# A change to a kernel

A Trainium2 kernel in Tile. Each change is traced through the code before it is run; then its result is given, and at the end why.

## The inputs

From the reference program:

~~~python
D_MODEL = 1024
BATCH = 1
SEQ = 256
DEPTH = 1
CHUNK = 64
N_HEADS_A = 4
HEAD_DIM_A = 64
WIDTH_A = N_HEADS_A * 2 * HEAD_DIM_A
Q_BLOCK = 128
N_HEADS_B = 8
HEAD_DIM_B = 64
WIDTH_B = N_HEADS_B * HEAD_DIM_B
N_PREV_CHUNKS = 8
REL_CLIP = 128
IN_COLS = 3 * WIDTH_A + 3 * WIDTH_B + 2 * D_MODEL
N_EXPERTS = 32
TOP_K = 4
D_FF = 1024
SWIGLU_ALPHA = 1.702
SWIGLU_LIMIT = 7.0
EXPERT_BLOCK = 128
DEEPNORM_ALPHA = (2 * DEPTH) ** 0.25
DEEPNORM_BETA = (8 * DEPTH) ** -0.25
LN_EPS = 1e-5
kernel_name = "hybrid_diffattn_chunkband_moe_deepnorm"
_drawn_inputs = setup_inputs
def setup_inputs(seed: int = 0) -> dict:
    key = jax.random.key(seed)
    ks = jax.random.split(key, 24)
    L, D, E, F = DEPTH, D_MODEL, N_EXPERTS, D_FF
    nrm = lambda k, shape: jax.random.normal(k, shape, jnp.float32)
    col_scale = np.ones((IN_COLS,), np.float32)
    col_scale[2 * WIDTH_A:3 * WIDTH_A] = DEEPNORM_BETA
    col_scale[3 * WIDTH_A + 2 * WIDTH_B:3 * WIDTH_A + 3 * WIDTH_B] = DEEPNORM_BETA
    return {
        "x": nrm(ks[0], (BATCH, SEQ, D)),
        "ln_in_g": 1.0 + 0.05 * nrm(ks[1], (D,)),
        "ln_in_b": 0.02 * nrm(ks[2], (D,)),
        "w_in": nrm(ks[3], (L, D, IN_COLS)) * (D ** -0.5) * jnp.asarray(col_scale),
        "b_gate": 0.02 * nrm(ks[4], (L, 2 * D)),
        "lambda_q1": 0.1 * nrm(ks[5], (L, HEAD_DIM_A)),
        "lambda_k1": 0.1 * nrm(ks[6], (L, HEAD_DIM_A)),
        "lambda_q2": 0.1 * nrm(ks[7], (L, HEAD_DIM_A)),
        "lambda_k2": 0.1 * nrm(ks[8], (L, HEAD_DIM_A)),
        "subln_w": 1.0 + 0.05 * nrm(ks[9], (L, 2 * HEAD_DIM_A)),
        "rel_bias": 0.1 * nrm(ks[10], (L, N_HEADS_B, 2 * REL_CLIP + 1)),
        "w_branch_a": nrm(ks[11], (L, WIDTH_A, D)) * (WIDTH_A ** -0.5) * DEEPNORM_BETA,
        "w_branch_b": nrm(ks[12], (L, WIDTH_B, D)) * (WIDTH_B ** -0.5) * DEEPNORM_BETA,
        "w_out": nrm(ks[13], (L, D, D)) * (D ** -0.5) * DEEPNORM_BETA,
        "ln1_g": 1.0 + 0.05 * nrm(ks[14], (L, D)),
        "ln1_b": 0.02 * nrm(ks[15], (L, D)),
        "w_router": nrm(ks[16], (L, D, E)) * (D ** -0.5),
        "b_router": 0.01 * nrm(ks[17], (L, E)),
        "w_exp_in": nrm(ks[18], (L, E, D, 2 * F)) * (D ** -0.5) * DEEPNORM_BETA,
        "b_exp_in": 0.01 * nrm(ks[19], (L, E, 2 * F)),
        "w_exp_out": nrm(ks[20], (L, E, F, D)) * (F ** -0.5) * DEEPNORM_BETA,
        "b_exp_out": 0.01 * nrm(ks[21], (L, E, D)),
        "ln2_g": 1.0 + 0.05 * nrm(ks[22], (L, D)),
        "ln2_b": 0.02 * nrm(ks[23], (L, D)),
    }
def setup_inputs(seed=0):
    import zlib
    import numpy as np
    out = dict(_drawn_inputs(seed))
    spreads = {}
    factors = {'b_gate': 8.0,
     'lambda_q1': 200.0,
     'lambda_k1': 4.376,
     'lambda_q2': 5.276,
     'lambda_k2': 7.898,
     'subln_w': 5.985,
     'rel_bias': 8.0,
     'w_branch_b': 3.266,
     'b_router': 21.388,
     'b_exp_in': 26.34,
     'b_exp_out': 8.0,
     'ln2_b': 2.913}
    for name, (base, spread) in spreads.items():
        noise = np.random.default_rng([zlib.crc32(name.encode()), seed]).standard_normal(out[name].shape)
        drawn = base * np.exp(spread * noise) if base else spread * noise
        out[name] = __import__('jax').numpy.asarray(drawn.astype(out[name].dtype))
    for name, factor in factors.items():
        out[name] = (out[name] * factor).astype(out[name].dtype)
    return out
~~~

## The kernel

This version passes the check below. Parts that the changes do not touch are left out, as marked.

~~~python
import math
from contextlib import ExitStack
import concourse.bass as bass
import concourse.tile as tile
from concourse import mybir
from concourse.masks import make_identity
from concourse._compat import with_exitstack
F32 = mybir.dt.float32
F32R = mybir.dt.float32r
BF16 = mybir.dt.bfloat16
I32 = mybir.dt.int32
AF = mybir.ActivationFunctionType
ALU = mybir.AluOpType
AX = mybir.AxisListType
ET = mybir.EngineType
PSUM = bass.MemoryType.PSUM
DRAM = bass.MemoryType.DRAM
P = 128
D = 1024
S = 256
NT = S // P
KC = D // P
HA = 4
HB = 8
DH = 64
NE = 32
FF = 1024
CAP = 64
REL = 128
LN_EPS = 1e-5
ALPHA = 2.0 ** 0.25
LAM_INIT = 0.8 - 0.6 * math.exp(-0.3 * 0)
SW_ALPHA = 1.702
SW_LIMIT = 7.0
NEG = -1e30
# ... lines 36 to 43 left out
):
    nc = tc.nc
    V, A, G, T = nc.vector, nc.scalar, nc.gpsimd, nc.tensor
    const = ctx.enter_context(tc.tile_pool(name="const", bufs=1))
    ring_a = ctx.enter_context(tc.tile_pool(name="ring_a", bufs=5))
    dram = ctx.enter_context(tc.tile_pool(name="dram", bufs=1, space=DRAM))
    es_late, es_heads, es_early = ExitStack(), ExitStack(), ExitStack()
    keep = ctx.enter_context(tc.tile_pool(name="keep", bufs=1))
    late = es_late.enter_context(tc.tile_pool(name="late", bufs=1, side="right"))
    heads = es_heads.enter_context(tc.tile_pool(name="heads", bufs=1, side="right"))
    early = es_early.enter_context(tc.tile_pool(name="early", bufs=1, side="right"))
    ps = ctx.enter_context(tc.tile_pool(name="ps", bufs=1, space=PSUM))
    n_bank = dict.fromkeys(("sc", "po", "mm", "tr"), 0)
    def bank(shape, name, tag):
        n_bank[tag] += 1
        return ps.tile(shape, F32, name=name, tag=f"{tag}{n_bank[tag] % 2}")
    def wslot(pool, name):
        return pool.tile([P, 4096], F32, name=name, tag="w")
    n_turn = [0]
    def turn_by_turn(shape, name):
        n_turn[0] += 1
        return keep.tile(shape, F32, name=name, tag=f"f{n_turn[0] % 4}")
    def row_on_all(v, n=D):
        return bass.AP(tensor=v.tensor, offset=v.offset, ap=[[0, P], [1, n]])
    w_in_v = w_in[0].rearrange("(k p) c -> p k c", p=P)
    def load_w_in(c, parts=1):
        w = wslot(ring_a, f"win{c}").rearrange("p (k c) -> p k c", k=KC)
        n = KC // parts
        for k in range(0, KC, n):
            nc.sync.dma_start(w[:, k:k + n, :], w_in_v[:, k:k + n, c * 512:(c + 1) * 512])
        return w
    def evac(i, dst, src):
        if i % 2:
            A.copy(dst, src)
            return None
        return V.tensor_copy(dst, src)
    pows = []
    def rsqrt_eps(pool, var, shape, name):
        ve = pool.tile(shape, F32, name=f"{name}_ve", tag="rs_ve", bufs=2)
        V.tensor_scalar(ve, var, LN_EPS, None, op0=ALU.add)
        r = pool.tile(shape, F32, name=f"{name}_r", tag="rs_r", bufs=2)
        pows.append(G.tensor_tensor(r, ve, nhalf[:, :shape[1]], op=ALU.pow))
        return r
    def ln_stats(halves, name, done=0):
        st = const.tile([P, 2, 6], F32, name=f"{name}_st", tag="ln_st", bufs=2)
        for j in range(2):
            V.bn_stats(st[:, j, :], halves[j])
        mv = const.tile([P, 2], F32, name=f"{name}_mv", tag="ln_mv", bufs=2)
        V.bn_aggr(mv, st)
        return mv[:, 0:1], rsqrt_eps(const, mv[:, 1:2], [P, 1], name)
    def ln_apply(halves, mu, r, g, b, dst):
        for j in range(2):
            c = slice(j * 512, (j + 1) * 512)
            V.scalar_tensor_tensor(dst[:, c], halves[j], mu, g[j], op0=ALU.subtract, op1=ALU.mult)
        for j in range(2):
            c = slice(j * 512, (j + 1) * 512)
            last = V.scalar_tensor_tensor(dst[:, c], dst[:, c], r, b[j], op0=ALU.mult, op1=ALU.add)
        return last
    def two(ap):
        return [ap[:, j * 512:(j + 1) * 512] for j in range(2)]
    def split(hi, lo, src):
        A.copy(hi, src)
        return V.tensor_tensor(lo, src, hi, op=ALU.subtract)
    W_TAGS = (late, ("w_hi", 4), ("w_lo", 4))
    A_TAGS = (heads, ("oaT0", 1), ("oaT1", 1))
    B_TAGS = (heads, ("obT0", 1), ("obT1", 1))
    F_TAGS = (keep, ("f0", 1), ("f1", 1))
    def split_w(src, name, tags=W_TAGS, eng=V):
        got = []
        n = src.shape[1]
        step = n // 2 if tags is W_TAGS else n
        for k in range(0, n, step):
            part = src[:, k:k + step, :]
            hi, lo = [tags[0].tile(list(part.shape), F32R, name=f"{name}_{k}_{i}", tag=t, bufs=bufs)
                      for i, (t, bufs) in enumerate(tags[1:])]
            A.copy(hi, part)
            (eng[k // step % len(eng)] if isinstance(eng, tuple) else eng).tensor_tensor(lo, part, hi, op=ALU.subtract)
            got += [(hi[:, i, :], lo[:, i, :]) for i in range(step)]
        return got
    def mm3(dst, a, b, first, last):
        T.matmul(dst, a[0], b[0], start=first, stop=False)
        T.matmul(dst, a[0], b[1], start=False, stop=False)
        return T.matmul(dst, a[1], b[0], start=False, stop=last)
    ident = const.tile([P, P], F32, name="ident")
    nhalf = const.tile([P, 8], F32, name="nhalf")
    ones_row = const.tile([1, P], F32, name="ones_row")
    hr = [[keep.tile([P, 512], F32, name=f"hr{t}{j}", tag=f"t{2 * t + j}") for j in range(2)] for t in range(NT)]
    va = early.tile([P, NT, 512], F32, name="va")
    def stay_warm(n, tag="tr1"):
        pw = ps.tile([P, P], F32, name="warm", tag=tag)
        for _ in range(n):
            T.matmul(pw, ident, ident, start=True, stop=True)
# ... lines 136 to 138 left out
    gb_in = early.tile([4, 512], F32, name="gb_in", tag="obs")
# ... lines 140 to 144 left out
    rb = early.tile([HB, 2 * REL + 1], F32, name="rb")
    bg_row = early.tile([16, P], F32, name="bg_row")
    subw = early.tile([P, 1], F32, name="subw")
    lamv = early.tile([1, 4, DH], F32, name="lamv")
    wr = early.tile([P, KC, NE], F32, name="wr")
    br = early.tile([1, NE], F32, name="br")
    gb1 = early.tile([2 * KC, P], F32, name="gb1")
    be_f = early.tile([P, 512], F32, name="be_f", tag="be_f")
# ... lines 153 to 159 left out
    gb2 = const.tile([16, P], F32, name="gb2")
# ... lines 161 to 169 left out
    A.activation(ones_row, ones_row, AF.Exp, scale=0.0)
    stay_warm(8)
    sel = late.tile([4, 4, P], F32R, name="sel", tag="hT_lo")
    V.tensor_copy(sel, ident[0:4, 0:4, None].to_broadcast([4, 4, P]))
    gbs = [late.tile([4, 512], F32R, name=f"gbs{i}", tag=f"mg{i}") for i in range(2)]
# ... lines 175 to 181 left out
    hT = (const.tile([P, KC, S], F32R, name="hT_hi", tag="h1"), late.tile([P, KC, S], F32R, name="hT_lo", tag="hT_lo"))
    stats = [ln_stats(two(xt[0]), "ln0_0")]
    def centre(t, j):
        c = slice(j * 512, (j + 1) * 512)
        V.scalar_tensor_tensor(hr[t][j], xt[t][:, c], stats[t][0], gb[0][j], op0=ALU.subtract, op1=ALU.mult)
    def finish(t, j):
        V.scalar_tensor_tensor(hr[t][j], hr[t][j], stats[t][1], gb[1][j], op0=ALU.mult, op1=ALU.add)
    def turn(t, kk):
        pt = bank([P, 4, P], f"ht{t}_{kk}", "tr")
        for j in range(4):
            T.transpose(pt[:, j, :], hr[t][kk][:, j * P:(j + 1) * P], ident)
        hi, lo_ = [h[:, kk * 4:kk * 4 + 4, t * P:(t + 1) * P] for h in hT]
        A.copy(hi, pt)
        return lambda: V.tensor_tensor(lo_, pt, hi, op=ALU.subtract)
    pm_va = [bank([P, 512], f"pR2_{t}", "mm") for t in range(NT)]
    ws = {}
    def rows_part(t, k2):
        for a, b in ((0, 0), (1, 0), (0, 1)):
            for k in range(k2, k2 + 2):
                T.matmul(pm_va[t], hT[a][:, k, t * P:(t + 1) * P], ws[k2][k % 2][b],
                         start=(k == 0 and a == 0 and b == 0), stop=(k == KC - 1 and b == 1))
    def split_va(k2, tags, eng):
        ws[k2] = split_w(w_va[:, k2:k2 + 2, :], f"w2_{k2}", tags, eng)
# ... lines 205 to 228 left out
    qa = early.tile([P, HA, S], F32, name="qa")
    ka = early.tile([P, HA, S], F32, name="ka")
    def first_split(u):
        w, c = ((w_qa, 0), (w_ka, 1))[u // 4]
        return split_w(w[:, :, u % 4 * P:(u % 4 + 1) * P], f"w{c}_{u % 4}", (A_TAGS, B_TAGS, W_TAGS, W_TAGS)[u % 4])
    def first_mm(u, ws):
        if u % 2 == 0:
            pm_first.append(bank([P, 2, S], f"pT{u // 4}_{u}", "mm"))
        for k in range(KC):
            mm3(pm_first[-1][:, u % 2, :], ws[k], [h[:, k, :] for h in hT], k == 0, k == KC - 1)
        if u % 2:
            evac(u // 2, (qa, ka)[u // 4][:, u % 4 - 1:u % 4 + 1, :], pm_first[-1])
# ... lines 241 to 250 left out
    bg = const.tile([P, 16], F32, name="bg")
    sub08 = const.tile([P, 1], F32, name="sub08")
    nlam = const.tile([P, 1], F32, name="nlam")
    g1p = early.tile([P, 2 * KC], F32, name="g1p")
    wrg = const.tile([P, KC, NE], F32, name="wrg")
    rows = const.tile([P, 2, NE], F32, name="rows")
    ext = early.tile([HB, 384], F32, name="ext")
# ... lines 258 to 260 left out
    lp = early.tile([1, 2, DH], F32, name="lp")
    V.tensor_tensor(lp, lamv[:, 0::2, :], lamv[:, 1::2, :], op=ALU.mult)
    ls = early.tile([1, 2], F32, name="ls")
    V.tensor_reduce(ls, lp, axis=AX.X, op=ALU.add)
    le = early.tile([1, 2], F32, name="le")
    A.activation(le, ls, AF.Exp)
    l1 = early.tile([1, 1], F32, name="l1")
    V.tensor_tensor(l1, le[:, 0:1], le[:, 1:2], op=ALU.subtract)
    l2 = early.tile([1, 1], F32, name="l2")
    V.tensor_scalar(l2, l1, LAM_INIT, -1.0, op0=ALU.add, op1=ALU.mult)
    def small_1():
        pt = bank([P, 16 + 2 * KC + 1], "small", "tr")
        T.transpose(pt[:, 0:16], bg_row, ident[0:16, 0:16])
        T.transpose(pt[:, 16:16 + 2 * KC], gb1, ident[0:2 * KC, 0:2 * KC])
        T.matmul(pt[:, 16 + 2 * KC:], ones_row, l2, start=True, stop=True)
        V.tensor_copy(bg, pt[:, 0:16])
        V.tensor_copy(g1p, pt[:, 16:16 + 2 * KC])
        V.tensor_copy(nlam, pt[:, 16 + 2 * KC:])
    row = early.tile([1, 2, NE], F32, name="row")
    def small_2():
        V.tensor_tensor(wrg, wr, g1p[:, 0:KC, None].to_broadcast([P, KC, NE]), op=ALU.mult)
        pt = bank([1, 2, NE], "rows_ps", "tr")
        for i in range(2):
            for k in range(KC):
                T.matmul(pt[:, i, :], g1p[:, i * KC + k:i * KC + k + 1], wr[:, k, :],
                         start=(k == 0), stop=(k == KC - 1))
        V.tensor_scalar(row[:, 0, :], pt[:, 0, :], -1.0, None, op0=ALU.mult)
        V.tensor_tensor(row[:, 1, :], pt[:, 1, :], br, op=ALU.add)
    def small_3():
        pt = bank([P, 2, NE], "rows_all", "tr")
        T.matmul(pt, ones_row, row, start=True, stop=True)
        V.tensor_copy(rows, pt)
    ltri = const.tile([P, P], BF16, name="ltri")
    ones_b = const.tile([P, P], BF16, name="ones_b")
    ones_f = early.tile([P, P], F32, name="ones_f", tag="osq")
# ... lines 296 to 303 left out
    bias_a = early.tile([P, HA, S], F32, name="bias_a")
# ... lines 305 to 307 left out
    ext_d = dram.tile([HB, 384], F32, name="ext_d")
    bias_b = early.tile([P, HB, S], F32, name="bias_b")
# ... lines 310 to 319 left out
    W_COLS = (3, 4, 5, 9, 6, 7, 8)
    w_of, split_of, pm_of = {}, {}, {}
    def load_next():
        c = W_COLS[len(w_of)]
        w_of[c] = load_w_in(c)
    def prep(u):
        c, i = W_COLS[u // 4], u % 4
        src = w_of[c][:, 2 * i:2 * i + 2, :] if c == 5 else w_of[c][:, :, i * P:(i + 1) * P]
        split_of[u] = split_w(src, f"w{c}_{i}", eng=(V, G) if u in ON_POOL else V)
        if i == 3 and len(w_of) < len(W_COLS):
            load_next()
# ... lines 331 to 358 left out
    def lazily(pool, shape, name, tag, dt=F32):
        got = []
        def get():
            if not got:
                got.append(pool.tile(shape, dt, name=name, tag=tag))
            return got[0]
        return get
# ... lines 366 to 369 left out
    def gates(i):
        return gate_tiles[i]()
    oaT = [heads.tile([P, HA, S], F32R, name=f"oaT{i}", tag=f"oaT{i}") for i in range(2)]
    obT = [lazily(heads, [P, 4, S], f"obT{i}", f"obT{i}", F32R) for i in range(2)]
    class Probabilities:
        def __init__(self, name, t, bias):
            self.name, self.t, self.n, self.bias = name, t, (t + 1) * P, bias
            self.mx = early.tile([P, 2, 4], F32, name=f"{name}_mx{t}", tag="mx", bufs=2)
            self.sm = early.tile([P, 2, 4], F32, name=f"{name}_sm{t}", tag="sm", bufs=2)
            self.pr, self.pm = None, {}
        def multiply(self, qT, kT, j0, hb, kind):
            t, n = self.t, self.n
            pm = [bank([P, hb, n], f"{self.name}_s{t}_{j0}_{c}", kind) for c in range(2)]
            for j in range(hb):
                for c in range(2):
                    T.matmul(pm[c][:, j, :], qT[c * 64:c * 64 + 64, j0 + j, t * P:(t + 1) * P],
                             kT[c * 64:c * 64 + 64, j0 + j, 0:n], start=True, stop=True)
            self.pm[j0] = pm
# ... lines 388 to 401 left out
        def exps(self, j0, hb):
            for c in range(2):
                for j in range(j0, j0 + hb):
                    A.activation(self.pr[c][:, j, :], self.pr[c][:, j, :], AF.Exp, bias=self.mx[:, c, j:j + 1],
                                 accum_out=self.sm[:, c, j:j + 1])
        def sums(self):
            self.rs = early.tile([P, 2, 4], F32, name=f"{self.name}_rs{self.t}", tag="rsum", bufs=2)
            V.reciprocal(self.rs, self.sm)
    n_T = [0]
    def transposed(src, name, by=None):
        m = len(src)
        n_T[0] += 1
        dst = late.tile([P, m, P], F32, name=name, tag=f"mg{n_T[0] % 2}")
        for i in range(0, m, 4):
            pt = bank([P, 4, P], f"{name}_ps{i}", "tr")
            for j in range(4):
                T.transpose(pt[:, j, :], src[i + j], ident)
            evac(1 if m == 4 else i // 4, dst[:, i:i + 4, :], pt)
        return [dst[:, i, :] for i in range(m)]
# ... lines 421 to 423 left out
    aT, o_a, pT = {}, {}, {0: [], 1: []}
    def differences(t):
        p = pa[t]
        p.sums()
        rl = early.tile([P, 4], F32, name=f"rl{t}", tag="rl", bufs=2)
        V.tensor_scalar(rl, p.rs[:, 1, :], nlam, None, op0=ALU.mult)
        for h in range(HA):
            V.tensor_scalar(p.pr[1][:, h, :], p.pr[1][:, h, :], rl[:, h:h + 1], None, op0=ALU.mult)
        for h in range(HA):
            V.scalar_tensor_tensor(p.pr[0][:, h, :], p.pr[0][:, h, :], p.rs[:, 0, h:h + 1], p.pr[1][:, h, :],
                                   op0=ALU.mult, op1=ALU.add)
    def turn_a(t):
        aT[t] = transposed([pa[t].pr[0][:, h, kc * P:(kc + 1) * P] for kc in range(t + 1) for h in range(HA)], f"aT{t}")
    def values_a(t):
# ... lines 438 to 442 left out
        o = early.tile([P, HA, P], F32, name=f"oas{t}", tag="oas")
        sq = early.tile([P, P], F32, name=f"osq{t}", tag="osq")
        ss = early.tile([P, HA], F32, name=f"oss{t}", tag="oss", bufs=2)
# ... lines 446 to 448 left out
        ms = early.tile([P, HA], F32, name=f"oms{t}", tag="oms", bufs=2)
        V.tensor_scalar(ms, ss, 1.0 / P, None, op0=ALU.mult)
        o_a[t] = o, rsqrt_eps(early, ms, [P, HA], f"rms{t}")
    def norm_a(t):
        o, r = o_a[t]
        V.tensor_tensor(o, o, r[:, :, None].to_broadcast([P, HA, P]), op=ALU.mult)
    def finish_a(t):
        o, r = o_a[t]
        pt = bank([P, HA, P], f"oaT_ps{t}", "tr")
        for h in range(HA):
            T.transpose(pt[:, h, :], o[:, h, :], ident)
        full = early.tile([P, HA, P], F32, name=f"oaf{t}", tag="oas")
        V.tensor_scalar(full, pt, sub08, None, op0=ALU.mult)
        A.copy(oaT[0][:, :, t * P:(t + 1) * P], full)
        G.tensor_tensor(oaT[1][:, :, t * P:(t + 1) * P], full, oaT[0][:, :, t * P:(t + 1) * P], op=ALU.subtract)
    be_rest = [be_f]
    def split_be(i):
        be_p = early.tile([P, 512], BF16, name=f"be_p{i}", tag="be_p", bufs=3)
        G.tensor_copy(be_p, be_rest[i])
        G.dma_start(be_d[i], be_p)
        if i < 2:
            be_n = early.tile([P, 512], F32, name=f"be_f{i}", tag=("obs", "be_f")[i])
            G.tensor_tensor(be_n, be_rest[i], be_p, op=ALU.subtract)
            be_rest.append(be_n)
    def turn_b(t, n):
        pT[t] += transposed([pb[t].pr[c][:, j, n * P:(n + 1) * P] for j in range(4) for c in range(2)], f"bT{t}_{n}")
    def divide_b(t):
        p = pb[t]
        p.sums()
        for c in range(2):
            G.tensor_tensor(p.pr[c], p.pr[c], p.rs[:, c, :, None].to_broadcast([P, 4, p.n]), op=ALU.mult)
    def values_b(t):
        po = bank([P, 4, P], f"ob{t}", "po")
        for j in range(4):
            for kc in range(t + 1):
                for c in range(2):
                    h = 2 * j + c
                    T.matmul(po[c * 64:c * 64 + 64, j, :], vb()[:, kc, h * DH:(h + 1) * DH], pT[t][kc * 8 + h],
                             start=(kc == 0), stop=(kc == t))
        split(obT[0]()[:, :, t * P:(t + 1) * P], obT[1]()[:, :, t * P:(t + 1) * P], po)
    def new_b():
        pb.extend(Probabilities("b", t, lambda c, j0, hb, o: bias_v[:, c, j0:j0 + hb, S - 1 - o::-1]) for t in range(NT))
    be_d = dram.tile([3, P, 512], BF16, name="be_d")
    ON_POOL = range(5, 10)
# ... lines 493 to 517 left out
    for _ in range(5):
# ... lines 519 to 539 left out
    obT = [o() for o in obT]
    def load_rows(src, rows, name, ring):
        w = wslot(ring, name).rearrange("p (k c) -> p k c", k=4)
        nc.sync.dma_start(w, src[rows:rows + 512, :].rearrange("(k p) c -> p k c", p=P))
        return w
    wba = load_rows(w_branch_a[0], 0, "wba", ring_a)
    wbb = load_rows(w_branch_b[0], 0, "wbb", ring_a)
    mid = ctx.enter_context(tc.tile_pool(name="mid", bufs=1))
    ring_b = ctx.enter_context(tc.tile_pool(name="ring_b", bufs=2))
    wo = [load_rows(w_out[0], i * 512, f"wo{i}", ring_a) for i in range(2)]
    g1_b = [mid.tile([P, 512], F32, name=f"g1_{n}", tag=f"t{4 + n}") for n in range(2)]
    b1_b = [mid.tile([P, 512], F32, name=f"b1_{n}", tag=f"t{6 + n}") for n in range(2)]
# ... lines 552 to 554 left out
    mgT_lo = late.tile([P, KC, S], F32R, name="mgT_lo", tag="hT_lo")
    mgT = ([late.tile([P, 4, S], F32R, name=f"mgT_hi{i}", tag=f"mg{i}") for i in range(2)],
# ... lines 557 to 568 left out
        V.tensor_tensor(full, full, g, op=ALU.add)
        split(*[m[i // 4][:, i % 4:i % 4 + 2, :] for m in mgT], full)
    es_heads.close()
    ring_d = ctx.enter_context(tc.tile_pool(name="ring_d", bufs=1))
    r1 = [keep.tile([P, D], F32, name=f"r1_{t}", tag=f"f{2 + t}") for t in range(NT)]
    pm = [[bank([P, 512], f"mo{t}_{n}", ("po", "sc")[n]) for t in range(NT)] for n in range(2)]
    def w_out_part(n, t, kk, ws):
        first, last = ((0, KC - 1), (4 + 2 * t, 3))[n]
        for k in range(kk, kk + len(ws)):
            mm3(pm[n][t], [m[k // 4][:, k % 4, t * P:(t + 1) * P] for m in mgT], ws[k - kk], k == first, k == last)
    def residual(n, t):
        c = slice(n * 512, (n + 1) * 512)
        V.scalar_tensor_tensor(r1[t][:, c], hr[t][n], ALPHA, pm[n][t], op0=ALU.mult, op1=ALU.add)
    slots = const.tile([P, 2, CAP], F32, name="slots")
    G.iota(slots, pattern=[[0, 2], [1, CAP]], base=1, channel_multiplier=0, allow_small_or_imprecise_dtypes=True)
    sel_be = const.tile([3 * NE, NE], BF16, name="sel_be")
    for i in range(3):
        V.tensor_copy(sel_be[i * NE:(i + 1) * NE, :], ident[i * NE:(i + 1) * NE, i * NE:(i + 1) * NE])
    alpha_id = const.tile([P, P], F32, name="alpha_id")
    V.tensor_scalar(alpha_id, ident, ALPHA, None, op0=ALU.mult)
    gate = const.tile([P, NT, NE], F32, name="gate")
    mask = const.tile([P, NT, NE], BF16, name="mask")
    mask_f = const.tile([P, NT, NE], F32, name="mask_f")
    rank = const.tile([P, NT, NE], F32, name="rank")
    lg = const.tile([P, NT, NE], F32, name="lg")
    cnt = const.tile([1, NE], I32, name="cnt")
    top = const.tile([P, NT, 8], F32, name="top")
    first = const.tile([P, NT, 8], F32, name="first")
# ... lines 597 to 600 left out
    def residual_sum(t, q):
        T.matmul(acc[t][q // 2][:, q % 2 * 256:q % 2 * 256 + 256], alpha_id, h1[:, t, q * 256:(q + 1) * 256],
                 start=(q % 2 == 0), stop=False)
    def turn_r(t, kk):
        pt = bank([P, 4, P], f"rt{t}_{kk}", "tr")
        for j in range(4):
            T.transpose(pt[:, j, :], r1[t][:, (kk * 4 + j) * P:(kk * 4 + j + 1) * P], ident)
        A.copy(rT[kk][:, :, t * P:(t + 1) * P], pt)
    def logits_part(t, kk):
        for k in range(kk * 4, kk * 4 + 4):
            T.matmul(pl[:, t, :], rT[kk][:, k % 4, t * P:(t + 1) * P], wrg[:, k, :], start=(k == 0), stop=(k == KC - 1))
    def logits(t, mu, rs):
        V.scalar_tensor_tensor(lg[:, t, :], rows[:, 0, :], mu, pl[:, t, :], op0=ALU.mult, op1=ALU.add)
        V.scalar_tensor_tensor(lg[:, t, :], lg[:, t, :], rs, rows[:, 1, :], op0=ALU.mult, op1=ALU.add)
    def choose(t):
        V.max(top[:, t, :], lg[:, t, :])
        V.tensor_copy(first[:, t, 0:4], top[:, t, 0:4])
        rep = const.tile([P, NE], F32, name=f"rep{t}", tag="rep", bufs=2)
        V.match_replace(rep, first[:, t, :], lg[:, t, :], 3e38)
        V.tensor_scalar(mask[:, t, :], rep, 3e38, None, op0=ALU.is_equal)
        V.tensor_scalar(mask_f[:, t, :], rep, 3e38, None, op0=ALU.is_equal)
    def ranks(t):
        if t:
            T.matmul(pr[:, 1, :], ones_b, mask[:, 0, :], start=True, stop=False)
        T.matmul(pr[:, t, :], ltri, mask[:, t, :], start=(t == 0), stop=True)
        V.scalar_tensor_tensor(rank[:, t, :], pr[:, t, :], 1.0, mask_f[:, t, :], op0=ALU.add, op1=ALU.mult)
    def gate_exp(t):
        nmax = const.tile([P, 1], F32, name=f"nmax{t}", tag="nmax", bufs=2)
        V.tensor_scalar(nmax, top[:, t, 0:1], -1.0, None, op0=ALU.mult)
        ex = const.tile([P, NE], F32, name=f"ex{t}", tag="ex", bufs=2)
        A.activation(ex, lg[:, t, :], AF.Exp, bias=nmax)
        return ex
    def gate_values(t, ex):
        V.tensor_tensor(ex, ex, mask_f[:, t, :], op=ALU.mult)
        sm = const.tile([P, 1], F32, name=f"gs{t}", tag="gs", bufs=2)
        V.tensor_reduce(sm, ex, axis=AX.X, op=ALU.add)
        rs = const.tile([P, 1], F32, name=f"gr{t}", tag="gr", bufs=2)
        V.reciprocal(rs, sm)
        V.tensor_scalar(gate[:, t, :], ex, rs, None, op0=ALU.mult)
    def onehot(e, t, oh, rk):
        V.tensor_scalar(oh[:, t, :], slots[:, 0, :], rk, None, op0=ALU.is_equal)
    def gather_part(t, px, oh):
        for n in range(2):
            T.matmul(px[n * 64:(n + 1) * 64, :], oh[:, t, :], h1[:, t, n * 512:(n + 1) * 512],
                     start=(t == 0), stop=(t == NT - 1))
    def h1_centre(t, j, mu):
        c = slice(j * 512, (j + 1) * 512)
        V.scalar_tensor_tensor(h1[:, t, c], r1[t][:, c], mu, g1_b[j], op0=ALU.subtract, op1=ALU.mult)
    def h1_finish(t, j, rs):
        c = slice(j * 512, (j + 1) * 512)
        V.scalar_tensor_tensor(h1[:, t, c], h1[:, t, c], rs, b1_b[j], op0=ALU.mult, op1=ALU.add)
    def wo_src(n, kk):
        return wo[kk // 4][:, kk % 4:kk % 4 + 2, n * 512:(n + 1) * 512]
    def bn(t, j):
        V.bn_stats(st[:, t, j, :], r1[t][:, j * 512:(j + 1) * 512])
    def aggregate(t):
        mv = const.tile([P, 2], F32, name=f"ln1_mv{t}", tag="ln_mv", bufs=2)
        V.bn_aggr(mv, st[:, t])
        return mv[:, 0:1], rsqrt_eps(const, mv[:, 1:2], [P, 1], f"ln1_{t}")
    def normal_on_pool(dst, src, m, g, b, name):
        shift = const.tile([P, 1], F32, name=name, tag="shift")
        V.scalar_tensor_tensor(shift, m[0], -1.0, m[1], op0=ALU.mult, op1=ALU.mult)
        A.activation(dst, src, AF.Identity, bias=shift, scale=m[1])
        G.tensor_tensor(dst, dst, g, op=ALU.mult)
        G.tensor_tensor(dst, dst, b, op=ALU.add)
    st = const.tile([P, NT, 2, 6], F32, name="ln1_st")
    in_order = ExitStack()
# ... lines 668 to 670 left out
    for kk in range(0, KC, 2):
# ... lines 672 to 678 left out
        if kk == 0:
            parts = const.tile([P, 2, 2, 512], F32R, name="wo1_6", tag="h1")
# ... lines 681 to 689 left out
    m0 = aggregate(0)
    w_out_part(1, 1, 6, ws1[6])
    h1 = const.tile([P, NT, D], F32, name="h1", tag="h1")
    for j in range(2):
        h1_centre(0, j, m0[0])
    for j in range(2):
        h1_finish(0, j, m0[1])
    w_out_part(1, 1, 4, ws1[4])
    rT = [keep.tile([P, 4, S], F32, name=f"rT{i}", tag=f"f{i}") for i in range(2)]
# ... lines 699 to 709 left out
    m1 = aggregate(1)
    logits(0, *m0)
    choose(0)
    normal_on_pool(h1[:, 1, 512:], r1[1][:, 512:], m1, g1_b[1], b1_b[1], "ln1_shift")
    ex0 = gate_exp(0)
    h1_centre(1, 0, m1[0])
    logits_part(1, 0)
    logits_part(1, 1)
    ranks(0)
    acc = [[bank([P, 512], f"acc{t}{n}", ("po", "sc")[t]) for n in range(2)] for t in range(NT)]
    residual_sum(0, 0)
    residual_sum(0, 1)
    residual_sum(0, 2)
    logits(1, *m1)
    oh = mid.tile([P, NT, CAP], F32, name="oh0_0", tag="t4")
# ... lines 725 to 743 left out
    ring_c = ctx.enter_context(tc.tile_pool(name="ring_c", bufs=2, side="right"))
    order = (ring_b,) * 2 + (ring_a,) * 3 + (ring_d,) + (ring_a,) * 2 + (ring_c,) * 2
    n_piece = [0]
    def piece(name):
        n_piece[0] += 1
        return wslot(order[(n_piece[0] - 1) % len(order)], name)
    be = keep.tile([3 * NE, 2 * FF], BF16, name="be", tag="f0")
    G.dma_start(be, be_d.rearrange("i (e a) c -> (i e) (a c)", e=NE))
    def load_in(e):
        w1 = []
        for i in range(4):
            w = piece(f"w1_{e}_{i}").rearrange("p (k f) -> p k f", k=2)
            nc.sync.dma_start(w, w_exp_in[0, e, i * 256:(i + 1) * 256, :].rearrange("(p k) f -> p k f", k=2))
            w1.append(w)
        return w1
    def load_out(e):
        w2 = []
        for i in range(2):
            w = piece(f"w2_{e}_{i}").rearrange("p (k f) -> p k f", k=4)
            src = w_exp_out[0, e, i * 512:(i + 1) * 512, :].rearrange("(p k) f -> p k f", k=4)
            n = 2 if e == NE - 1 and i else 4
            for k in range(0, 4, n):
                nc.sync.dma_start(w[:, k:k + n, :], src[:, k:k + n, :])
            w2.append(w)
        return w2
    def output_biases():
        beo = keep.tile([NE, D], F32, name="beo", tag="f2")
        G.dma_start(beo, b_exp_out[0])
        pg = ps.tile([NE, NT, P], F32, name="gT_ps", tag="tr0")
        for t in range(NT):
            T.transpose(pg[:, t, :], gate[:, t, :], ident)
        gateT = mid.tile([NE, NT, P], F32, name="gateT", tag="t7")
        V.tensor_copy(gateT, pg)
        for t in range(NT):
            for n in range(2):
                T.matmul(acc[t][n], gateT[:, t, :], beo[:, n * 512:(n + 1) * 512], start=False, stop=False)
    def shifted(e, b):
        if b == 0:
            return [rank[:, t, e:e + 1] for t in range(NT)]
        rk = const.tile([P, NT, 1], F32, name=f"rk{e}_{b}", tag="rk", bufs=2)
        V.tensor_scalar(rk, rank[:, :, e:e + 1], -float(CAP * b), None, op0=ALU.add)
        return [rk[:, t, :] for t in range(NT)]
    def onehots(e, b, rk):
        oh = mid.tile([P, NT, CAP], F32, name=f"oh{e}_{b}", tag="t7" if b else "t6")
        for t in range(NT):
            onehot(e, t, oh, rk[t])
        return oh
    def gated(e, rk, og):
        for t in range(NT):
            dst, src = (og[:, t, 1, :], slots[:, 0, :]) if e % 2 else (og[:, t, 0::2, :], slots)
            V.tensor_scalar(dst, src, rk[t], gate[:, t, e:e + 1], op0=ALU.is_equal, op1=ALU.mult)
    def gated_twice(e, b, rk, og):
        for t in range(NT):
            V.tensor_scalar(og[:, t], slots, rk[t], gate[:, t, e:e + 1], op0=ALU.is_equal, op1=ALU.mult)
    def gather_rows(e, b, oh):
        px = ps.tile([P, 512], F32, name=f"px{e}_{b}", tag="tr0")
        for t in range(NT):
            gather_part(t, px, oh)
        return gathered(e, b, px)
    def gathered(e, b, px):
        xr = keep.tile([P, 512], F32, name=f"xr{e}_{b}", tag="t0")
        A.copy(xr, px)
        return xr
    def scatter_matrices(e, og, last=False):
        pst = ps.tile([P, 2, NT, P], F32, name=f"pst{e}", tag="tr0" if last else "tr1")
        for n in range(2):
            for t in range(NT):
                T.transpose(pst[:, n, t, :], og[:, t, n:n + 2, :].rearrange("p a b -> p (a b)"), ident)
        st = mid.tile([P, 2, NT, P], F32, name=f"st{e}", tag="t4")
        V.tensor_copy(st, pst)
        return st
    def scatter_matrix(e, b, og, st):
        pst = ps.tile([P, NT, P], F32, name=f"pstx{e}_{b}", tag="tr0")
        for t in range(NT):
            T.transpose(pst[:, t, :], og[:, t].rearrange("p a b -> p (a b)"), ident)
        V.tensor_copy(st, pst)
    def gather_T(e, b, xr):
        pt = ps.tile([P, 4, P], F32, name=f"pxt{e}_{b}", tag="tr0")
        xv = xr.rearrange("r (i p j) -> r i j p", p=P, j=2)
        for m in range(4):
            T.transpose(pt[:, m, :], xv[:, m // 2, m % 2, :], ident)
        xe = (mid if b else keep).tile([P, KC, CAP], F32, name=f"xe{e}_{b}", tag="t7" if b else "t1")
        A.copy(xe.rearrange("p (n m) s -> p n m s", n=2), pt.rearrange("p m (n s) -> p n m s", n=2))
        return xe
    def spread(i):
        pb = ps.tile([P, 512], F32, name=f"gb2_{i}", tag="tr0")
        for c in range(4):
            T.matmul(pb[:, c * P:(c + 1) * P], ident[0:16, i * 4 + c:i * 4 + c + 1].to_broadcast([16, P]), gb2,
                     start=True, stop=True)
        A.copy((g2, b2)[i // 2][i % 2], pb)
    def gemm1(e, b, xe, w1):
        gu = [ps.tile([P, 512], F32, name=f"gu{e}_{b}_{i}", tag=f"mm{i}") for i in range(2)]
        for k in range(KC):
            if e == NE - 1 and b == 0 and k == KC - 2:
                spread(0)
            for i in range(2):
                for half in range(2):
                    f = i * FF + half * 512
                    T.matmul(gu[i][half * 64:half * 64 + 64, :], xe[:, k, :], w1[k // 2][:, k % 2, f:f + 512],
                             start=(k == 0), stop=False)
        for i in range(2):
            for half in range(2):
                f = i * FF + half * 512
                T.matmul(gu[i][half * 64:half * 64 + 64, :], sel_be[:, e:e + 1].to_broadcast([3 * NE, CAP]),
                         be[:, f:f + 512], start=False, stop=True)
        return gu
    def act(e, b, gu):
        both = keep.tile([P, 2, 512], F32, name=f"gu{e}_{b}", tag="f1")
        g, u = both[:, 0, :], both[:, 1, :]
        sg = keep.tile([P, 512], F32, name=f"sg{e}_{b}", tag="t2")
        V.tensor_scalar(g, gu[0], SW_LIMIT, None, op0=ALU.min)
        A.activation(sg, g, AF.Sigmoid, scale=SW_ALPHA)
        V.tensor_scalar(u, gu[1], SW_LIMIT, -SW_LIMIT, op0=ALU.min, op1=ALU.max)
        V.scalar_tensor_tensor(u, u, 1.0, g, op0=ALU.add, op1=ALU.mult)
        V.tensor_tensor(u, u, sg, op=ALU.mult)
        return u
    def act_T(e, b, a, last=False):
        pt = ps.tile([P, 4, P], F32, name=f"pt{e}_{b}", tag="mm0" if last else "tr0" if b else "tr1")
        av = a.rearrange("r (p q) -> r q p", q=4)
        for q in range(4):
            T.transpose(pt[:, q, :], av[:, q, :], ident)
        aT = (mid if b else keep).tile([P, 4, P], F32, name=f"aTe{e}_{b}", tag="t0" if last else "t7" if b else "t3")
        A.copy(aT, pt)
        return aT
    def gemm2(e, b, aT, w2, swap, between=None, last=False):
        py = ps.tile([P, 512], F32, name=f"py{e}_{b}", tag="mm1" if last else "tr0" if b else "tr1")
        for half in range(2):
            if half and between:
                between()
            for q in range(4):
                for n in range(2):
                    m = n ^ swap
                    T.matmul(py[m * 64:m * 64 + 64, :], aT[:, q, half * 64:half * 64 + 64],
                             w2[half][:, q, n * 512:(n + 1) * 512],
                             start=(half == 0 and q == 0), stop=(half == 1 and q == 3))
        return py
    def results(e, y, py):
        for m in range(2):
            copy = (A.copy, A.copy if e == NE - 1 else V.tensor_copy)[m]
            copy(y[m * 64:m * 64 + 64, m ^ (e % 2), :], py[m * 64:m * 64 + 64, :])
    def scatter(st, y, last=False):
        for t in range(NT):
            for n in range(2):
                T.matmul(acc[t][n], st[:, n, t, :], y[:, n, :], start=False, stop=last)
    def extra(e, b, w1, w2):
        own = keep.tile([P, D], F32, name=f"own{e}_{b}", tag="f2")
        y = own[:, 0:512]
        og = own[:, 512:768].rearrange("p (t a s) -> p t a s", t=NT, a=2)
        st = own[:, 768:1024].rearrange("p (t s) -> p t s", t=NT)
        rk = shifted(e, b)
        xe = gather_T(e, b, gather_rows(e, b, onehots(e, b, rk)))
        gated_twice(e, b, rk, og)
        gu = gemm1(e, b, xe, w1)
        a = act(e, b, gu)
        scatter_matrix(e, b, og, st)
        py = gemm2(e, b, act_T(e, b, a), w2, 0)
        A.copy(y, py)
        for t in range(NT):
            for n in range(2):
                r = slice(n * 64, n * 64 + 64)
                T.matmul(acc[t][n], st[r, t, :], y[r, :], start=False, stop=False)
    xe = gather_T(0, 0, gathered(0, 0, px))
    residual_sum(1, 3)
    aT_last = []
    for e in range(NE):
        more = e + 1 < NE
        if e < NE - 1:
            w1 = load_in(e)
            if e == NE - 2:
                w1_last = load_in(e + 1)
        else:
            w1 = w1_last
        w2_before, w2 = w2 if e else None, load_out(e)
        n_e = nc.values_load(cnt[0:1, e:e + 1], engines=[ET.PE, ET.Activation, ET.DVE], min_val=0, max_val=S)
        with tc.If(n_e > CAP):
            extra(e, 1, w1, w2)
            with tc.If(n_e > 2 * CAP):
                extra(e, 2, w1, w2)
                with tc.If(n_e > 3 * CAP):
                    extra(e, 3, w1, w2)
        if e and more:
            results(e - 1, y, py)
        if e % 2 == 0:
            if e:
                prev = (st, y)
            og = mid.tile([P, NT, 3, CAP], F32, name=f"og{e}", tag="t5")
            y = keep.tile([P, 2, 512], F32, name=f"y{e}", tag="f3")
        if not more:
            g2 = two(keep.tile([P, D], F32, name="g2", tag="f2"))
            b2 = [mid.tile([P, 512], F32, name=f"b2_{n}", tag=f"t{6 + n}") for n in range(2)]
        gated(e, shifted(e, 0), og)
        oh = onehots(e + 1, 0, shifted(e + 1, 0)) if more else None
        gu = gemm1(e, 0, xe, w1)
        a = act(e, 0, gu)
        xr = gather_rows(e + 1, 0, oh) if more else None
        if not more:
            spread(1)
            def between():
                aT_last.append(act_T(e, 0, a, True))
                spread(2)
            py = gemm2(e - 1, 0, aT, w2_before, 0, between)
            results(e - 1, y, py)
            spread(3)
        if e % 2:
            st = scatter_matrices(e, og, not more)
        elif e:
            scatter(*prev)
            if e == 12:
                output_biases()
        aT = act_T(e, 0, a) if more else aT_last[0]
        if more:
            xe = gather_T(e + 1, 0, xr)
        if e != NE - 2:
            py = gemm2(e, 0, aT, w2, e % 2, last=not more)
    results(NE - 1, y, py)
    scatter(st, y, last=True)
    r2 = piece("r2")[:, 0:2 * D].rearrange("p (t n c) -> p t n c", t=NT, n=2)
    m0 = ln_stats(acc[0], "ln2_0")
    normal_on_pool(r2[:, 0, 0], acc[0][0], m0, g2[0], b2[0], "ln2_shift")
    nc.sync.dma_start(out[0, 0:P, 0:512], r2[:, 0, 0])
    m1 = ln_stats(acc[1], "ln2_1")
    for t, n in ((0, 1), (1, 0), (1, 1)):
        m = (m0, m1)[t]
        V.scalar_tensor_tensor(r2[:, t, n], acc[t][n], m[0], g2[n], op0=ALU.subtract, op1=ALU.mult)
        V.scalar_tensor_tensor(r2[:, t, n], r2[:, t, n], m[1], b2[n], op0=ALU.mult, op1=ALU.add)
        nc.sync.dma_start(out[0, t * P:(t + 1) * P, n * 512:(n + 1) * 512], r2[:, t, n])
    in_order.close()
_INS = ["x", "ln_in_g", "ln_in_b", "w_in", "b_gate", "lambda_q1", "lambda_k1", "lambda_q2", "lambda_k2",
        "subln_w", "rel_bias", "w_branch_a", "w_branch_b", "w_out", "ln1_g", "ln1_b",
        "w_router", "b_router", "w_exp_in", "b_exp_in", "w_exp_out", "b_exp_out", "ln2_g", "ln2_b"]
_OUTS = [((1, 256, 1024), "float32")]
def kernel(**inputs):
# ... lines 976 to 982 left out
    for name in _INS:
        a = _np.ascontiguousarray(inputs[name])
        arrays[f"in_{name}_dram"] = a
        args.append(nc.dram_tensor(f"in_{name}_dram", a.shape, _mybir.dt.from_np(a.dtype), kind="ExternalInput").ap())
    for i, (shape, dtype) in enumerate(_OUTS):
        dt = _mybir.dt.from_np(_np.dtype(dtype))
        args.append(nc.dram_tensor(f"out_{i}_dram", shape, dt, kind="ExternalOutput").ap())
# ... lines 990 to 995 left out
~~~

## The check

Each version is built for the chip and then run in the instruction-level simulator with its race detector on. The run must end, and the outputs must be finite and agree with the reference within bounds. A version can fail by a data race, a semaphore race, a deadlock, NaN or inf, wrong values, a read of memory that it has not written, or a refusal by the build. The simulator fills memory that was never written with NaN and refuses most reads of bytes that still belong to an earlier tile. Tile gives a tile its slot at its first write; tiles of one tag take their slots in the order in which the code first writes them, while other ready work may be reordered; a deadlock over slots is found when the kernel is built.

## Change 1, to the kernel above

~~~diff
--- before.py
+++ after.py
@@ -652,18 +652,18 @@
     def wo_src(n, kk):
         return wo[kk // 4][:, kk % 4:kk % 4 + 2, n * 512:(n + 1) * 512]
     def bn(t, j):
-        V.bn_stats(st[:, t, j, :], r1[t][:, j * 512:(j + 1) * 512])
-    def aggregate(t):
-        mv = const.tile([P, 2], F32, name=f"ln1_mv{t}", tag="ln_mv", bufs=2)
+        V.bn_stats(ln1_st[:, t, j, :], r1[t][:, j * 512:(j + 1) * 512])
+    def aggregate(t, st, name):
+        mv = const.tile([P, 2], F32, name=f"{name}_mv{t}", tag="ln_mv", bufs=2)
         V.bn_aggr(mv, st[:, t])
-        return mv[:, 0:1], rsqrt_eps(const, mv[:, 1:2], [P, 1], f"ln1_{t}")
+        return mv[:, 0:1], rsqrt_eps(const, mv[:, 1:2], [P, 1], f"{name}_{t}")
     def normal_on_pool(dst, src, m, g, b, name):
         shift = const.tile([P, 1], F32, name=name, tag="shift")
         V.scalar_tensor_tensor(shift, m[0], -1.0, m[1], op0=ALU.mult, op1=ALU.mult)
         A.activation(dst, src, AF.Identity, bias=shift, scale=m[1])
         G.tensor_tensor(dst, dst, g, op=ALU.mult)
         G.tensor_tensor(dst, dst, b, op=ALU.add)
-    st = const.tile([P, NT, 2, 6], F32, name="ln1_st")
+    ln1_st = const.tile([P, NT, 2, 6], F32, name="ln1_st", tag="ln1_st")
     in_order = ExitStack()
     in_order.enter_context(tc.manual_schedule(engines={ET.PE, ET.DVE, ET.Activation, ET.Pool}))
     ws = {kk: split_w(wo_src(0, kk), f"wo0_{kk}") for kk in (0, 2)}
@@ -687,7 +687,7 @@
         w_out_part(1, 0, kk, ws1[kk])
     residual(1, 0)
     bn(0, 1)
-    m0 = aggregate(0)
+    m0 = aggregate(0, ln1_st, "ln1")
     w_out_part(1, 1, 6, ws1[6])
     h1 = const.tile([P, NT, D], F32, name="h1", tag="h1")
     for j in range(2):
@@ -707,7 +707,7 @@
     residual(1, 1)
     turn_r(1, 1)
     bn(1, 1)
-    m1 = aggregate(1)
+    m1 = aggregate(1, ln1_st, "ln1")
     logits(0, *m0)
     choose(0)
     normal_on_pool(h1[:, 1, 512:], r1[1][:, 512:], m1, g1_b[1], b1_b[1], "ln1_shift")
@@ -761,9 +761,9 @@
         for i in range(2):
             w = piece(f"w2_{e}_{i}").rearrange("p (k f) -> p k f", k=4)
             src = w_exp_out[0, e, i * 512:(i + 1) * 512, :].rearrange("(p k) f -> p k f", k=4)
-            n = 2 if e == NE - 1 and i else 4
-            for k in range(0, 4, n):
-                nc.sync.dma_start(w[:, k:k + n, :], src[:, k:k + n, :])
+            n = 512 if e == NE - 1 and i else D
+            for c in range(0, D, n):
+                nc.sync.dma_start(w[:, :, c:c + n], src[:, :, c:c + n])
             w2.append(w)
         return w2
     def output_biases():
@@ -804,8 +804,8 @@
         xr = keep.tile([P, 512], F32, name=f"xr{e}_{b}", tag="t0")
         A.copy(xr, px)
         return xr
-    def scatter_matrices(e, og, last=False):
-        pst = ps.tile([P, 2, NT, P], F32, name=f"pst{e}", tag="tr0" if last else "tr1")
+    def scatter_matrices(e, og):
+        pst = ps.tile([P, 2, NT, P], F32, name=f"pst{e}", tag="tr1")
         for n in range(2):
             for t in range(NT):
                 T.transpose(pst[:, n, t, :], og[:, t, n:n + 2, :].rearrange("p a b -> p (a b)"), ident)
@@ -834,8 +834,9 @@
     def gemm1(e, b, xe, w1):
         gu = [ps.tile([P, 512], F32, name=f"gu{e}_{b}_{i}", tag=f"mm{i}") for i in range(2)]
         for k in range(KC):
-            if e == NE - 1 and b == 0 and k == KC - 2:
-                spread(0)
+            if e == NE - 1 and b == 0 and k in (2, 4, 6):
+                for i in {2: (0,), 4: (1, 2), 6: (3,)}[k]:
+                    spread(i)
             for i in range(2):
                 for half in range(2):
                     f = i * FF + half * 512
@@ -857,19 +858,17 @@
         V.scalar_tensor_tensor(u, u, 1.0, g, op0=ALU.add, op1=ALU.mult)
         V.tensor_tensor(u, u, sg, op=ALU.mult)
         return u
-    def act_T(e, b, a, last=False):
-        pt = ps.tile([P, 4, P], F32, name=f"pt{e}_{b}", tag="mm0" if last else "tr0" if b else "tr1")
+    def act_T(e, b, a):
+        pt = ps.tile([P, 4, P], F32, name=f"pt{e}_{b}", tag="tr0" if b else "tr1")
         av = a.rearrange("r (p q) -> r q p", q=4)
         for q in range(4):
             T.transpose(pt[:, q, :], av[:, q, :], ident)
-        aT = (mid if b else keep).tile([P, 4, P], F32, name=f"aTe{e}_{b}", tag="t0" if last else "t7" if b else "t3")
+        aT = (mid if b else keep).tile([P, 4, P], F32, name=f"aTe{e}_{b}", tag="t7" if b else "t3")
         A.copy(aT, pt)
         return aT
-    def gemm2(e, b, aT, w2, swap, between=None, last=False):
-        py = ps.tile([P, 512], F32, name=f"py{e}_{b}", tag="mm1" if last else "tr0" if b else "tr1")
+    def gemm2(e, b, aT, w2, swap):
+        py = ps.tile([P, 512], F32, name=f"py{e}_{b}", tag="tr0" if b else "tr1")
         for half in range(2):
-            if half and between:
-                between()
             for q in range(4):
                 for n in range(2):
                     m = n ^ swap
@@ -877,14 +876,29 @@
                              w2[half][:, q, n * 512:(n + 1) * 512],
                              start=(half == 0 and q == 0), stop=(half == 1 and q == 3))
         return py
+    def gemm2_last(e, aT, w2):
+        py = [ps.tile([P, 512], F32, name=f"py{e}_{n}", tag=f"mm{n}") for n in range(2)]
+        for half in range(2):
+            for n in range(2):
+                for q in range(4):
+                    m = q % 2
+                    T.matmul(py[n][m * 64:m * 64 + 64, :], aT[:, q, half * 64:half * 64 + 64],
+                             w2[half][:, q, n * 512:(n + 1) * 512],
+                             start=(half == 0 and q < 2), stop=(half == 1 and q > 1))
+        return py
     def results(e, y, py):
         for m in range(2):
-            copy = (A.copy, A.copy if e == NE - 1 else V.tensor_copy)[m]
+            copy = (A.copy, V.tensor_copy)[m]
             copy(y[m * 64:m * 64 + 64, m ^ (e % 2), :], py[m * 64:m * 64 + 64, :])
-    def scatter(st, y, last=False):
+    def scatter(st, y):
         for t in range(NT):
             for n in range(2):
-                T.matmul(acc[t][n], st[:, n, t, :], y[:, n, :], start=False, stop=last)
+                T.matmul(acc[t][n], st[:, n, t, :], y[:, n, :], start=False, stop=False)
+    def scatter_halves(st, y):
+        for t in range(NT):
+            for n in range(2):
+                r = slice(n * 64, n * 64 + 64)
+                T.matmul(acc[t][n], st[r, t, :], y[r, :], start=False, stop=False)
     def extra(e, b, w1, w2):
         own = keep.tile([P, D], F32, name=f"own{e}_{b}", tag="f2")
         y = own[:, 0:512]
@@ -898,22 +912,12 @@
         scatter_matrix(e, b, og, st)
         py = gemm2(e, b, act_T(e, b, a), w2, 0)
         A.copy(y, py)
-        for t in range(NT):
-            for n in range(2):
-                r = slice(n * 64, n * 64 + 64)
-                T.matmul(acc[t][n], st[r, t, :], y[r, :], start=False, stop=False)
+        scatter_halves(st, y)
     xe = gather_T(0, 0, gathered(0, 0, px))
     residual_sum(1, 3)
-    aT_last = []
     for e in range(NE):
         more = e + 1 < NE
-        if e < NE - 1:
-            w1 = load_in(e)
-            if e == NE - 2:
-                w1_last = load_in(e + 1)
-        else:
-            w1 = w1_last
-        w2_before, w2 = w2 if e else None, load_out(e)
+        w1, w2 = load_in(e), load_out(e)
         n_e = nc.values_load(cnt[0:1, e:e + 1], engines=[ET.PE, ET.Activation, ET.DVE], min_val=0, max_val=S)
         with tc.If(n_e > CAP):
             extra(e, 1, w1, w2)
@@ -921,52 +925,69 @@
                 extra(e, 2, w1, w2)
                 with tc.If(n_e > 3 * CAP):
                     extra(e, 3, w1, w2)
-        if e and more:
+        if e:
             results(e - 1, y, py)
         if e % 2 == 0:
             if e:
                 prev = (st, y)
-            og = mid.tile([P, NT, 3, CAP], F32, name=f"og{e}", tag="t5")
+            og = mid.tile([P, NT, 3, CAP] if e < NE - 2 else [P, 2, NT, 2, CAP], F32, name=f"og{e}", tag="t5")
             y = keep.tile([P, 2, 512], F32, name=f"y{e}", tag="f3")
         if not more:
             g2 = two(keep.tile([P, D], F32, name="g2", tag="f2"))
             b2 = [mid.tile([P, 512], F32, name=f"b2_{n}", tag=f"t{6 + n}") for n in range(2)]
-        gated(e, shifted(e, 0), og)
+        if e < NE - 2:
+            gated(e, shifted(e, 0), og)
+        else:
+            gated_twice(e, 0, shifted(e, 0), og[:, e % 2])
         oh = onehots(e + 1, 0, shifted(e + 1, 0)) if more else None
         gu = gemm1(e, 0, xe, w1)
         a = act(e, 0, gu)
         xr = gather_rows(e + 1, 0, oh) if more else None
-        if not more:
-            spread(1)
-            def between():
-                aT_last.append(act_T(e, 0, a, True))
-                spread(2)
-            py = gemm2(e - 1, 0, aT, w2_before, 0, between)
-            results(e - 1, y, py)
-            spread(3)
-        if e % 2:
-            st = scatter_matrices(e, og, not more)
+        if e >= NE - 2:
+            if more:
+                scatter(*prev)
+                st = mid.tile([P, 2, NT, P], F32, name=f"st{e}", tag="t4")
+            scatter_matrix(e, 0, og[:, e % 2], st[:, e % 2])
+        elif e % 2:
+            st = scatter_matrices(e, og)
         elif e:
             scatter(*prev)
             if e == 12:
                 output_biases()
-        aT = act_T(e, 0, a) if more else aT_last[0]
+        if not more:
+            scatter_halves(st[:, 0], y[:, 0, :])
+        aT = act_T(e, 0, a)
         if more:
             xe = gather_T(e + 1, 0, xr)
-        if e != NE - 2:
-            py = gemm2(e, 0, aT, w2, e % 2, last=not more)
-    results(NE - 1, y, py)
-    scatter(st, y, last=True)
+            py = gemm2(e, 0, aT, w2, e % 2 if e < NE - 2 else 0)
+    py = gemm2_last(NE - 1, aT, w2)
+    y = [keep.tile([P, 512], F32, name=f"y_last{n}", tag=f"t{n}") for n in range(2)]
+    bs = const.tile([P, NT, 2, 6], F32, name="ln2_st", tag="ln1_st")
+    for n in range(2):
+        A.copy(y[n][:, 0:256], py[n][:, 0:256])
+        V.tensor_copy(y[n][:, 256:], py[n][:, 256:])
+        for t in range(NT):
+            T.matmul(acc[t][n], st[:, 1, t, :], y[n], start=False, stop=True)
+        if n == 0:
+            for t in range(NT):
+                V.bn_stats(bs[:, t, n, :], acc[t][n])
     r2 = piece("r2")[:, 0:2 * D].rearrange("p (t n c) -> p t n c", t=NT, n=2)
-    m0 = ln_stats(acc[0], "ln2_0")
-    normal_on_pool(r2[:, 0, 0], acc[0][0], m0, g2[0], b2[0], "ln2_shift")
-    nc.sync.dma_start(out[0, 0:P, 0:512], r2[:, 0, 0])
-    m1 = ln_stats(acc[1], "ln2_1")
+    m = []
+    for t in range(NT):
+        V.bn_stats(bs[:, t, 1, :], acc[t][1])
+        m.append(aggregate(t, bs, "ln2"))
+    def centred(t, n):
+        V.scalar_tensor_tensor(r2[:, t, n], acc[t][n], m[t][0], g2[n], op0=ALU.subtract, op1=ALU.mult)
+    def finished(t, n):
+        V.scalar_tensor_tensor(r2[:, t, n], r2[:, t, n], m[t][1], b2[n], op0=ALU.mult, op1=ALU.add)
+    def store(t, n):
+        nc.sync.dma_start(out[0, t * P:(t + 1) * P, n * 512:(n + 1) * 512], r2[:, t, n])
+    normal_on_pool(r2[:, 0, 0], acc[0][0], m[0], g2[0], b2[0], "ln2_shift")
+    store(0, 0)
     for t, n in ((0, 1), (1, 0), (1, 1)):
-        m = (m0, m1)[t]
-        V.scalar_tensor_tensor(r2[:, t, n], acc[t][n], m[0], g2[n], op0=ALU.subtract, op1=ALU.mult)
-        V.scalar_tensor_tensor(r2[:, t, n], r2[:, t, n], m[1], b2[n], op0=ALU.mult, op1=ALU.add)
-        nc.sync.dma_start(out[0, t * P:(t + 1) * P, n * 512:(n + 1) * 512], r2[:, t, n])
+        centred(t, n)
+        finished(t, n)
+        store(t, n)
     in_order.close()
 _INS = ["x", "ln_in_g", "ln_in_b", "w_in", "b_gate", "lambda_q1", "lambda_k1", "lambda_q2", "lambda_k2",
         "subln_w", "rel_bias", "w_branch_a", "w_branch_b", "w_out", "ln1_g", "ln1_b",
~~~

### Trace

1. Hunks in order.
- `bn`/`aggregate`: the statistics tile is renamed `ln1_st` with tag `ln1_st`; `aggregate` takes tile and name.
- Two callers pass `ln1_st, "ln1"`.
- `load_out`: the last `w2` piece is split by columns (2 × 512), not by k.
- `scatter_matrices`: always PSUM tag `tr1`.
- `gemm1`: all four `spread(i)` move to k = 2, 4, 6 of expert 31 (`tr0`, writing `g2` on `f2`, `b2` on `t6`, `t7`).
- `act_T`, `gemm2`: `last` and `between` go.
- New `gemm2_last` (`mm0`, `mm1`), `scatter_halves` (K = 64 matmuls into `acc`).
- Loop: loads every trip, `results(e - 1)` for all e > 0, `og30` is `[P, 2, NT, 2, CAP]` on `t5`, `st30` on `t4`.
- Tail: `y_last0/1` on keep `t0`, `t1`; `bs` on `ln1_st`; final scatter and layer norm.

2. Rename. Does left-out code in lines 699 to 709 still need `st`? The printed users are `bn` and `aggregate`, both changed. In the loop, `st` is first read at e = 2 (`prev = (st, y)`) after e = 1 assigns it. `bs` has the shape of `ln1_st`, whose last reader is `m1 = aggregate(1, ...)`, long before the tail. `bs[:, t, 0]` is written at n = 0 and `bs[:, t, 1]` directly before `aggregate(t, bs, "ln2")`, so both halves exist when read.

3. Loads. `src[:, :, c:c + 512]` is `[128, 4, 512]` on both sides with 2 KiB runs; c = 0 and 512 cover D. The piece order is unchanged except at the end: formerly in(30), in(31), out(30), out(31), now in(30), out(30), in(31), out(31). Six pieces per expert over ten slots is the pattern of every earlier trip, and `w2_before` no longer holds pieces. Loads issue on the sync queue, whose waits are on PE readers of earlier experts, which need none of the later pieces. `r2` is piece 193, index 192 % 10 = 2, `ring_a`.

4. Sizes. `og30` is 2·2·2·64 = 512 floats, 2 KiB; `t5` already holds `g1_1` of 512 floats. `st30` is 512 floats on `t4`. Keep `t0`, `t1` held `hr` tiles of 512 floats. No growth.

5. Trip e = 30. `results(29, y28, py29)` runs, `prev = (st29, y28)`, then `og30` and `y30` are declared. `gated_twice` writes `og[:, 0][:, t]`, shape `[P, 2, 64]`, from `slots`; `og28` was last read by `scatter_matrices(29)` in trip 29. Is `st30` on the one `t4` slot written before `st29` is released? `scatter(*prev)` precedes `st = mid.tile(...)` and the copy in `scatter_matrix`, so the readers of `st29` come first. `y30` is first written in trip 31, after `scatter(*prev)` has read `y28`. `tr0` runs `px31`, `pstx30`, `pxt31`, each read out before the next. `py30` uses swap 0: partitions 0–63 hold columns 0–511, partitions 64–127 columns 512–1023.

6. Trip e = 31, values. `results(30, y, py)` has e % 2 = 0: m = 0 writes `y[0:64, 0]`, m = 1 writes `y[64:128, 1]`, since the index is `m ^ (e % 2)`. So of `y30` only `y[0:64, 0, :]` and `y[64:128, 1, :]` are written. In the passing code `results(NE - 1, y, py)` filled the other two quarters, `y[0:64, 1]` and `y[64:128, 0]`; that call is removed, and expert 31 now goes to `y_last`.

7. Who writes what `scatter_halves(st[:, 0], y[:, 0, :])` reads? Inside, `y[r, :]` with `r = slice(n * 64, n * 64 + 64)`:
- t = 0, n = 0: `y30[0:64, 0, :]`, written in step 6.
- t = 0, n = 1: `y30[64:128, 0, :]`. Nothing writes it under the name `y30`. The columns 512–1023 of expert 30 lie in `y30[64:128, 1, :]`.
Could another writer close this? `extra` uses a local `y` inside `own` on `f2`. `y` is reassigned only for even e, so at e = 31 it is `y30`. The `results` function changed only in its choice of engine. `scatter_halves` expects the layout that `extra` produces with `A.copy(y, py)`, one `[P, 512]` block, which `results` does not produce. The bytes at `f3`, partitions 64–127, first 2 KiB, were last written as `y28` by `results(29)` (m = 1, 1 ^ 1 = 0). The matmul into `acc[0][1]` therefore reads bytes of an earlier tile, outside any `If`, on every schedule. The simulator refuses such a read.

8. Is something met earlier, at build or in trip 31 before that matmul? Slots first. `spread(2)` and `spread(3)` write `b2` on `t6`, `t7`: `oh31_0` on `t6` was read by `gather_rows(31)` in trip 30, and `t7` users sit in the `If` blocks, which precede the declaration. `g2` on `f2` follows `own31_*` likewise. `tr0` in trip 31 carries four `gb2_i` tiles, each copied out by ScalarE, then `pstx31`. `tr1`: `py30` is read by `results(30)` at the top of the trip, before `pt31`. `aTe31` on `t3` follows `gemm2(30)`. No slot cycle appears.

9. Accumulation flags with `spread` inside `gemm1`. `spread` uses `start=True` on `tr0`, a bank apart from `mm0`, `mm1`; the Trainium skill, PSUM — Partial Sum Buffer, says such a matmul clears written-bits only in its own bank, so `gu` keeps accumulating.

10. Row tiles in `scatter_halves`. Operands start at partition 0 for n = 0 and 64 for n = 1, both operands alike, and write `acc[t][0]` and `acc[t][1]`, separate banks (`po` pair, `sc` pair). The neighbours before are transposes into `tr0`, the one after writes `tr1`. Whether the K = 64 writes could overlap an earlier full-array write into the same bank does not arise: K = 64 and K = 128 are not one tiling mode, and the pair that the Trainium skill, PSUM — Partial Sum Buffer, names is two TensorE writes from different row tiles of one tiling mode.

11. `gemm2_last`. Bank n, half 0: q = 0 starts partitions 0–63, q = 1 starts 64–127, different quadrants; q = 2, 3 and all of half 1 accumulate; stop at q = 2, 3 of half 1. Each half of the partitions holds a partial sum for the same 64 slots. `st[:, 1]` comes from `gated_twice`, which repeats the slot matrix in rows 0–63 and 64–127, so the K = 128 matmul adds both partials. This is right. `mm0`, `mm1` are free after `act` reads `gu`.

12. Tail copies. `A.copy(y[n][:, 0:256], py[n]...)` and `V.tensor_copy(y[n][:, 256:], py[n]...)` read one bank from two engines; both go through one Tile tensor, whose same-bank pairs of two engines Tile serializes. `t0` was freed by `gather_T(31)`, `t1` by `gemm1(31)`. `ln_mv` and `rs_r` have two slots for the two `ln2` results, both live to the end. All four quarters of `r2` are written before their stores.

13. Weighing. Slots, sizes, flags and the tail close. One fault is certain: `y30[64:128, 0, :]` is read by the second matmul of `scatter_halves` in trip 31 and never written as `y30`. It still holds `y28` data, so the refusal of a stale read should come before any NaN or wrong value in columns 512–1023. A build refusal or a bank conflict reported in the tail is only possible, and the latter would come later. The forecast is a read of another tile's bytes.

Verdict before the run: it reads memory that it has not written, or goes out of bounds (chance of passing: 3 in 100).

### Result

The version read memory that it had not written, or went out of bounds.

~~~text
RuntimeError: Attempt to read data for sbuf tensor y30_15533 (id: 1540) accessed memory that's potentially conflicting with
  - y28_14686 (line 934, id: 1465)
~~~

## Trying a fix

Step 7 found it: the message's y30_15533 is read by `scatter_halves` at partitions 64–127, where y28_14686 remains at index 0. `results(30)` must put both halves at index 0; pairing them there also keeps the operand one block, as `extra` supplies it.

~~~diff
--- before.py
+++ after.py
@@ -890,5 +890,5 @@
         for m in range(2):
             copy = (A.copy, V.tensor_copy)[m]
-            copy(y[m * 64:m * 64 + 64, m ^ (e % 2), :], py[m * 64:m * 64 + 64, :])
+            copy(y[m * 64:m * 64 + 64, m ^ (e % 2) if e < NE - 2 else 0, :], py[m * 64:m * 64 + 64, :])
     def scatter(st, y):
         for t in range(NT):
~~~

With the patch `results(30)` writes `y30[0:64, 0]` and `y30[64:128, 0]`, exactly what `scatter_halves` reads, with columns 0–511 and 512–1023 in the right halves. Index 1 stays unwritten and has no reader. No tile grows, no instruction is added, and earlier experts keep their layout. The remaining risk is a fault in code the run had not reached: `gemm2_last`, the copies into `y_last0/1` or the final statistics. Traced, these hold, so a pass is likely. Chance of passing: 88 in 100.

The patched version passed the check.

The pass confirms that every byte of `y[:, 0, :]` that `scatter_halves` reads in trip 31 is written as `y30`, and that the tail behind it holds in the check; the patched version was not run on a chip. The patch cures the fault and gives up nothing of the change. "`results(30)` must put both halves at index 0" is too strong: a reader taking `y[r, n, :]` at that call would also match. The change's other hunks were not tested alone.

## Why change 1 failed

The rule comes from the code and the check: for most reads, a matmul's operands such as `y30` here among them, a tile's bytes must be written under its own name before they are read, and tiles that share a slot do not inherit each other's contents.

In the original kernel the same `results` line was safe because `results(NE - 1, y, py)` filled the other two quarters before `scatter`.

A chip would be harmed (not run): expert 30's tokens would get columns 0–511 of expert 29's output added into columns 512–1023, in place of their own.

The trace in hindsight. Step 7 decided it, on the layout set out in step 6. One clause of step 8 is false: not all `t7` users sit in the `If` blocks, since `b1_1` and `gateT` (in `output_biases`, at `e == 12`) also take `t7` in `mid`; both are read long before `b2` is written, so the step's conclusion holds. The counts hold: 32 × 6 = 192 pieces before `r2`, slot index 2, `ring_a`; `og30` 512 floats per partition. Step 2 judged the rename from the printed users only, with lines 699 to 709 left out. The trace named no second fault. The patched version differs from the failing one only in `results`, so the doubts left in step 13, a build refusal and a bank conflict in the tail, are settled for the check, not for the chip.

To carry over. When a change hands a tile to a new reader, or removes one of two calls that each fill half of it, list the partition and index blocks the remaining writer fills and match them against the slices the new reader takes.
